# A change to a kernel

A Trainium2 kernel in raw Bass. Each change is traced through the code before it is run; then its result is given, and at the end why.

## The inputs

From the reference program:

~~~python
D_MODEL = 2048
BATCH = 1
SEQ = 512
DEPTH = 1
GRID_W = 64
NA_HEADS = 16
NA_HEAD_DIM = 64
NA_WIDTH = NA_HEADS * NA_HEAD_DIM
NA_WIN_ROWS = 8
NA_WIN_COLS = 16
NA_QBLOCK_COLS = 16
NA_KBLOCK_COLS = NA_QBLOCK_COLS + NA_WIN_COLS
ML_HEADS = 4
ML_HEAD_DIM = 256
ML_WIDTH = ML_HEADS * ML_HEAD_DIM
ML_CHUNK = 128
CONV_WIDTH = 3
D_FF = 5504
LN_EPS = 1e-5
NEG_BIG = -1e30
DEEPNORM_ALPHA = (2 * DEPTH) ** 0.25
DEEPNORM_BETA = (8 * DEPTH) ** -0.25
IN_SIZES = (3 * NA_WIDTH, ML_WIDTH, ML_WIDTH, ML_WIDTH, ML_WIDTH, 4 * ML_HEADS, 2 * D_MODEL)
IN_WIDTH = sum(IN_SIZES)
IN_SPLIT_POINTS = tuple(int(v) for v in np.cumsum(IN_SIZES)[:-1])
kernel_name = "hybrid_natten_mlstm_convglu_deepnorm"
_drawn_inputs = setup_inputs
def setup_inputs(seed: int = 0) -> dict:
    key = jax.random.key(seed)
    ks = jax.random.split(key, 20)
    f32 = jnp.float32
    nrm = lambda k, shape, sc: jax.random.normal(k, shape, f32) * sc
    L = DEPTH
    return {
        "x": nrm(ks[0], (BATCH, SEQ, D_MODEL), 1.0),
        "w_in": nrm(ks[1], (L, D_MODEL, IN_WIDTH), D_MODEL ** -0.5),
        "na_rpb": nrm(ks[2], (L, NA_HEADS, 2 * NA_WIN_ROWS - 1, 2 * NA_WIN_COLS - 1), 0.1),
        "ml_conv_w": nrm(ks[3], (L, CONV_WIDTH, 2 * ML_WIDTH), CONV_WIDTH ** -0.5),
        "ml_conv_b": nrm(ks[4], (L, 2 * ML_WIDTH), 0.02),
        "ml_igate_b": nrm(ks[5], (L, 2 * ML_HEADS), 0.1),
        "ml_fgate_b": jnp.linspace(3.0, 6.0, 2 * ML_HEADS, dtype=f32)[None, :] + nrm(ks[6], (L, 2 * ML_HEADS), 0.1),
        "ml_norm_w": 1.0 + nrm(ks[7], (L, ML_WIDTH), 0.1),
        "w_branch_na": nrm(ks[8], (L, NA_WIDTH, D_MODEL), NA_WIDTH ** -0.5),
        "w_branch_ml": nrm(ks[9], (L, ML_WIDTH, D_MODEL), ML_WIDTH ** -0.5),
        "w_out": nrm(ks[10], (L, D_MODEL, D_MODEL), D_MODEL ** -0.5 * DEEPNORM_BETA),
        "ln1_g": 1.0 + nrm(ks[11], (L, D_MODEL), 0.1),
        "ln1_b": nrm(ks[12], (L, D_MODEL), 0.02),
        "ffn_w_up": nrm(ks[13], (L, D_MODEL, 2 * D_FF), D_MODEL ** -0.5),
        "ffn_conv_w": nrm(ks[14], (L, CONV_WIDTH, D_FF), CONV_WIDTH ** -0.5),
        "ffn_conv_b": nrm(ks[15], (L, D_FF), 0.02),
        "ffn_w_down": nrm(ks[16], (L, D_FF, D_MODEL), D_FF ** -0.5 * DEEPNORM_BETA),
        "ln2_g": 1.0 + nrm(ks[17], (L, D_MODEL), 0.1),
        "ln2_b": nrm(ks[18], (L, D_MODEL), 0.02),
    }
def setup_inputs(seed=0):
    import zlib
    import numpy as np
    out = dict(_drawn_inputs(seed))
    spreads = {}
    factors = {'na_rpb': 8.0,
     'ml_conv_b': 8.0,
     'ml_igate_b': 46.005,
     'ml_norm_w': 3.755,
     'ln1_b': 2.775,
     'ffn_conv_b': 8.0,
     'ln2_b': 2.856}
    for name, (base, spread) in spreads.items():
        noise = np.random.default_rng([zlib.crc32(name.encode()), seed]).standard_normal(out[name].shape)
        drawn = base * np.exp(spread * noise) if base else spread * noise
        out[name] = __import__('jax').numpy.asarray(drawn.astype(out[name].dtype))
    for name, factor in factors.items():
        out[name] = (out[name] * factor).astype(out[name].dtype)
    return out
~~~

## The kernel

This version passes the check below. Parts that the changes do not touch are left out, as marked.

~~~python
import math
import numpy as np
import concourse.bass as bass
from concourse import mybir
from contextlib import ExitStack
F32 = mybir.dt.float32
F32R = mybir.dt.float32r
ACT = mybir.ActivationFunctionType
ALU = mybir.AluOpType
AX = mybir.AxisListType
P = 128
S = 512
D = 2048
KB = D // P
TT = S // P
# ... lines 16 to 26 left out
ML_H = 4
# ... lines 28 to 45 left out
U_ML = 0
U_NA = U_ML + ML_H * 24
# ... lines 48 to 59 left out
LAST_UNIT = [max(n for n, (b, _, _) in enumerate(BRANCH) if b == m) for m in range(KB)]
OPS = (2, 3, 4, 0, 5, 6, 1)
BANK = (0, 2, 1, 0, 1, 2, 1)
PRODUCT_BANK = (0, 4, 2, 0, 2, 4, 2)
# ... lines 64 to 69 left out
LN_COLS = 256
# ... lines 71 to 105 left out
def do(hooks, u):
    for step in hooks.get(u, ()):
        step()
def plus(*all_hooks):
    out = {}
    for hooks in all_hooks:
        for u, steps in hooks.items():
            out.setdefault(u, []).extend(steps)
    return out
def build(nc, x, w_in, na_rpb, ml_conv_w, ml_conv_b, ml_igate_b, ml_fgate_b, ml_norm_w, w_bna, w_bml,
          w_out, ln1_g, ln1_b, w_up, ffn_conv_w, ffn_conv_b, w_down, ln2_g, ln2_b, consts, out):
    ctx = ExitStack()
    with ctx:
# ... lines 119 to 129 left out
        xt_hi, xt_lo, x_f32 = x_hl[:, 0, :, :], x_hl[:, 1, :, :], x_hl[:, :, :, :].bitcast(F32)
# ... lines 131 to 135 left out
        row_a = sb("row_a", [ML_H, 2, 4, S], 128 * K)
# ... lines 137 to 141 left out
        ex = sb("ex", [ML_H, 2, S], 100 * K)
# ... lines 143 to 153 left out
        vtok_hi = sb("vtok_hi", [P, TT, 258], 176 * K, F32R)
# ... lines 155 to 177 left out
        gq = [[sb(f"gq{n}{q}", [P, 8, P], at * K) for q, at in enumerate(row)]
              for n, row in enumerate(((0, 8, 12, 4), (197, 176, 189, 193)))]
        gw_tiles = [sb(f"gw{n}", [P, 2, 8, P], at * K, F32R) for n, at in enumerate((16, 24, 160))]
        y_raw = [sb(f"y_raw{n}", [P, 4, S], at * K) for n, at in enumerate((168, 181, 64, 72))]
        namask = sb("namask", [P, NJ, 256], 189 * K)
        mb = sb("mb", [P, 8, 256], 160 * K)
        mh = [sb(f"mh{n}", [P, 7, 2, 256], at * K, F32R) for n, at in enumerate((168, 136))]
        mg = [sb(f"mg{n}", [P, 2, S], at * K) for n, at in enumerate((192, 184))]
        mt = sb("mt", [P, 2, S], 196 * K)
        opw = [sb(f"opw{n}", [P, W_PAIRS, 2, 256], at * K, F32R) for n, at in enumerate(W_OP_AT)]
        w_region = [sb(f"w_region{n}", [P, W_PAIRS, 512], at * K) for n, at in enumerate(W_REGION_AT)]
# ... lines 189 to 193 left out
        hs = [sb(f"hs{n}", [P, 8, 256], at * K) for n, at in enumerate((24, 160, 8))]
        quad = [[sb(f"quad{n}{q}", [P, 8, P], (at + 4 * q) * K) for q in range(4)] for n, at in enumerate((144, 168))]
# ... lines 196 to 207 left out
        region = [sb(f"region{n}", [P, PAIRS, 512], at * K) for n, at in enumerate(REGION_AT)]
# ... lines 209 to 211 left out
        x_hi = [sb(f"x_hi{n}", [P, S], at[0] * K, F32R) for n, at in enumerate(X_AT)]
        x_lo = [sb(f"x_lo{n}", [P, S], at[1] * K, F32R) for n, at in enumerate(X_AT)]
        p5b = sb("p5b", [P, 2, 512], 106 * K)
        u2b = sb("u2b", [P, 2, 512], 122 * K)
        racc = [[sb(f"racc{h}{n}", [P, 2, 512], at * K) for n, at in enumerate(row)] for h, row in enumerate(RES_AT)]
# ... lines 217 to 240 left out
        def ml_bank(h, c):
            return 2 * ((3 * h + c) % 2)
# ... lines 243 to 259 left out
        def bank_halves(bank):
            return ps[:, bank, :].rearrange("p (a t) -> p a t", a=2)
# ... lines 262 to 279 left out
        def w_place(n):
            step, rest = divmod(n, 14)
# ... lines 282 to 288 left out
        def left_piece(m):
            if m in (2, 5):
                cols = slice(1024 * (m == 5), 1024 * (m == 5) + 1024)
# ... lines 292 to 294 left out
        def down_place(n):
            step, rest = divmod(n - N_UP - N_LEFT, 21)
# ... lines 297 to 312 left out
        ps = ctx.enter_context(nc.psum_tensor("ps", [P, 8, 512], F32))
# ... lines 314 to 316 left out
        w_quad_in = [sem(f"w_quad_in{n}") for n in range(5)]
        t1_in = [sem(f"t1_in{n}") for n in range(2)]
        gq_in, gt1_in = quad_in, t1_in
        a_op_in = [sem(f"a_op_in{n}") for n in range(7)]
        res_piece_in = [sem(f"res_piece_in{n}") for n in range(4)]
        w_hi_ready, w_lo_ready, unit_used = sem("w_hi_ready"), sem("w_lo_ready"), sem("unit_used")
        names = """cols_done cols_ps const_in conv_a conv_b conv_sg mark e_done em_row exp_fx bank_read free_v gate_rows
            gb_bc gb_in op_hi op_lo op_used t_formed seed_done p5_copied u2_copied c11_done c21_done
            c22_done c12_done conv_done gelu_done mul_done ah_out left_done left_free p5_added
            u2_added y_rows h_evac s_formed a_hi_done a_lo_done hn_out hx_in gx_in h_scaled h_out
            h_own hn_cols_a hn_cols_v hn_done hn_rows ht_ps ident_in link_conv link_mg link_ml
            link_na link_wo link_gates ln_hn ln_std ln_var log_fx mask_in mix_done na_qk_done na_qk_hi na_v7 na_v_done na_vt_ps neg_fx pool_set
            out_done p_done pad_out par_done par_in par_ps pexp_done pt_done pt_ps pv_done pv_free
            qk_done qk_hi_done qk_lo_done qkt_done r_in rmask_done rows_a rscr_out s_done
            smx_done std_done sw_hi_done sw_lo_done table_in v_lo_done var_done vtok_done vtr_done
# ... lines 332 to 337 stand in the diff
        LATER = {"y_stored": ("par_in", 176), "xs_formed": ("xt_ps", 16), "xs_hi_done": ("xt_hi_done", 16), "xs_lo_done": ("xt_lo_done", 16),
                  "g_formed": ("wg_lo_done", 2), "g_hi": ("gate_rows", 2), "g_lo": ("cols_ps", 1), "g_used": ("par_done", 1),
                  "g_seed": ("wg_hi_done", 2), "g_p5": ("em_row", 1), "g_u2": ("exp_fx", 1), "g_u3": ("log_fx", 1),
                  "g_low": ("neg_fx", 1), "g_c22": ("rows_a", 1), "g_c12": ("cols_done", 1), "g_na_sum": ("par_ps", 1),
                  "g_ml_sum": ("pool_set", 5), "y_gated": ("std_done", ML_H), "g_na_sg": ("rmask_done", 4), "g_ml_sg": ("var_done", 4)}
        s.update({n: s[first] for n, (first, _) in LATER.items()})
        FROM = {n: count for n, (_, count) in LATER.items()}
        STARTS_AT_ONE = """w_done qk_done vtr_done y_mul pv_done na_vt_ps mix_done qkt_done pv_free
            free_v bank_read na_qk_done yna_h""".split()
        class Chain:
            def __init__(self, eng, semaphore):
                self.eng, self.sem, self.base, self.k = eng, semaphore, 0, 0
            def loop(self, base):
                self.base, self.k = base, 0
            def __call__(self, instruction):
# ... lines 353 to 358 left out
        def _(sp):
# ... lines 360 to 466 left out
            def spill(p):
                sp.wait_ge(s["a_lo_done"], 16 + p + 1)
                sp.dma_start(a_dram[p], ah[:, :, :, :].rearrange("p o h t -> p (o h t)").bitcast(F32)).then_inc(s["ah_out"], 16)
# ... lines 470 to 476 left out
            rows = lambda j: slice(j * P, (j + 1) * P)
            sp.wait_ge(s["op_lo"], N_W + 7 * (FB - 1))
            sp.dma_start(left_a[:, :, :], w_down[0][LEFT * P:(LEFT + 2) * P, :].rearrange("(b p) c -> p b c", p=P)).then_inc(loaded(5), 16)
            sp.wait_ge(s["ah_out"], 16 * PAIRS * NGROUP)
# ... lines 481 to 504 left out
        def _(pool):
# ... lines 506 to 543 left out
            pool.memset(row_a[:, :, :, :], 0.0).then_inc(s["pool_set"], 1)
# ... lines 545 to 547 left out
            pool.wait_ge(s["rows_a"], 1)
# ... lines 549 to 659 left out
            for c in range(4):
                pool.wait_ge(s["hn_cols_a"], c + 1)
                pool.wait_ge(s["hn_cols_v"], c + 1)
                for a in range(2):
                    cs = slice(a * 1024 + c * LN_COLS, a * 1024 + (c + 1) * LN_COLS)
                    pool.dma_start(hn_dram.rearrange("(t p) c -> p t c", p=P)[:, :, cs], res[:, :, cs]).then_inc(s["hn_out"], 16)
# ... lines 666 to 672 left out
            def load_chunk(c):
                n, t = c // 4, c % 4
                cs, rows = slice(n * 256, (n + 1) * 256), slice(t * P, (t + 1) * P)
# ... lines 676 to 682 left out
                pool.dma_start(hx[:, :], hn_dram[rows, cs]).then_inc(s["hx_in"], 16)
            def store_chunk(c):
                n, t = c // 4, c % 4
                cs, rows = slice(n * 256, (n + 1) * 256), slice(t * P, (t + 1) * P)
                pool.wait_ge(s["h_scaled"], c + 1)
                pool.dma_start(h_dram[rows, cs], hx[:, :]).then_inc(s["h_out"], 16)
# ... lines 689 to 707 left out
            pool.wait_ge(s["ah_out"], 16 * PAIRS * NGROUP)
# ... lines 709 to 734 left out
        def _(act):
            def hi(ub, u8, k):
                if isinstance(ub, int) and (ub < U_MG <= ub + k or ub + k >= U_END):
                    return
                act.wait_ge(weights_in[k % RAW], (u8 + k // RAW + 1) * 16)
                act.wait_ge(unit_used, ub + k + 1)
                nc.scalar.activation(whi[:, k % HL, :], raw[:, k % RAW, :], ACT.Copy).then_inc(w_hi_ready, 1)
            for n, (kb, blocks) in enumerate(X_PIECES):
                cs = slice(kb * P, (kb + blocks) * P)
                act.dma_start(x_tok[:, :, cs], x[0].rearrange("(t p) c -> p t c", p=P)[:, :, cs]).then_inc(x_in[n], 16)
            for n in range(8):
                for kb in range(2 * n, 2 * n + 2):
                    act.wait_ge(s["xt_ps"], kb + 1)
                    nc.scalar.activation(xt_hi[:, kb, :], ps[:, 4 + kb % 4, :], ACT.Copy).then_inc(s["xt_hi_done"], 1)
# ... lines 749 to 756 left out
            def log1p_exp():
                act.wait_ge(s["neg_fx"], 1)
                nc.scalar.activation(ex[:, :, :], ex[:, :, :], ACT.Exp).then_inc(s["exp_fx"], 1)
                act.wait_ge(s["exp_fx"], 1)
                nc.scalar.activation(ex[:, :, :], ex[:, :, :], ACT.Ln, bias=1.0).then_inc(s["log_fx"], 1)
            def exp_minus_m():
                act.wait_ge(s["rows_a"], 1)
                nc.scalar.activation(ex[:, :, :], mrow[:, :, :], ACT.Exp, scale=-1.0).then_inc(s["em_row"], 1)
            def ml_projections(h, hooks, first=0):
                ub, u8 = h * 24 + U_ML, h * 3 + U_ML // 8
                for u in range(24):
                    if u >= first:
                        hi(ub, u8, u + HL)
                    if u in (8, 16):
                        c = u // 8 - 1
                        for b in range(2):
                            act.wait_ge(s["qk_done"], h * 4 + (2 * c + b + 2))
                            nc.scalar.activation((qt_hi, kt_hi)[c][:, b, :], (qt, kt)[c][:, b, :], ACT.Copy).then_inc(s["qk_hi_done"], 1)
                    if u % 8 == 7:
                        c = u // 8
                        act.wait_ge(unit_used, ub + (8 * (c + 1) + HL))
                        if c < 2:
                            for b in range(2):
                                blk = h * 2 + (8 * c + b)
                                act.wait_ge(s["qk_done"], h * 4 + ((1 + b if c else 0) + 1))
                                act.wait_ge(s["qkt_done"], h * 4 + 1)
                                nc.scalar.activation(cv[:, b, :], ps[:, ml_bank(h, c) + b, :], ACT.Identity,
                                                     scale=par[:, bass.ds(blk + (PAR_MLW + 16), 1)],
                                                     bias=par[:, bass.ds(blk + PAR_MLB, 1)]).then_inc(s["conv_a"], 1)
                            for b in range(2):
                                act.wait_ge(s["conv_b"], h * 4 + (2 * c + b + 1))
                                nc.scalar.activation(sg[:, b, :], cv[:, b, :], ACT.Sigmoid).then_inc(s["conv_sg"], 1)
                        else:
                            act.wait_ge(s["vtr_done"], h + 1)
                            nc.scalar.activation(vt[:, :, :], ps[:, ml_bank(h, c):ml_bank(h, c) + 2, :], ACT.Copy).then_inc(s["free_v"], 1)
                    do(hooks, u)
            def mlstm(h):
                def v_token_major():
                    act.wait_ge(s["vtr_done"], h + 2)
                    act.wait_ge(s["pv_done"], h * 4 + 1)
                    nc.scalar.activation(vtok_hi[:, :, 0:256], ps[:, 4:6, :].rearrange("p b (t c) -> p (b t) c", t=2),
                                         ACT.Copy).then_inc(s["vtok_done"], 1)
                def decay(c):
# ... lines 800 to 804 left out
                    for n, (d, tc, dist, slot) in enumerate(work):
                        src = rmask if dist == 0 else rbc
                        e = nc.scalar.activation(wmat[:, d, slot * P:(slot + 1) * P], src[:, d, tc * P:(tc + 1) * P], ACT.Exp,
                                                 bias=bias_s[:, bass.ds(h + ((d * 4 + c) * 4 + dist) * 4, 1)])
# ... lines 809 to 821 left out
            ml_projections(0, {4: [gate_weights], 6: [lambda: act.wait_ge(s["par_done"], 1)], 8: [gate_copy], 10: [log1p_exp], 18: [exp_minus_m]}, first=4)
            for h in range(ML_H - 1):
                ml_projections(h + 1, mlstm(h))
            def na_v(i, hooks, first_out=3):
                ub, u8 = i * 24 + U_NA, i * 3 + U_NA // 8
                for u in range(8):
                    hi(ub, u8, u + HL)
# ... lines 829 to 835 left out
                    do(hooks, u)
            def na_qk(i, pr, hooks):
                ub, u8 = i * 24 + U_NA, i * 3 + U_NA // 8
                b0 = (2, 0)[pr]
                for u in range(8):
                    hi(ub, u8, 8 + 8 * pr + u + HL)
# ... lines 842 to 851 left out
                    do(hooks, u)
# ... lines 853 to 856 left out
            def softmax(i, pr, at):
# ... lines 858 to 867 left out
                return {at + 1: [lambda: exps(0)], at + 2: [lambda: exps(1)], at + 5: [lambda: pt_copy(0)],
                        min(at + 6, 7): [lambda: pt_copy(1)]} if at < 2 else \
                    {at + 1: [lambda: exps(0)], at + 2: [lambda: exps(1)], 7: [lambda: pt_copy(0), lambda: pt_copy(1)]}
            def y_out(i, pr, bank=4):
                act.wait_ge(s["ypv_done"], i * 2 + (pr + 1))
                act.wait_ge(s["y_stored"], FROM["y_stored"] + 16 * (ML_H + 2 * i + pr))
                nc.scalar.activation(by_strip(y_stage[:, :]), strips(ps[:, bank, :])[:, :, :, ::-1],
# ... lines 875 to 878 left out
            def gate_hi(n):
                step, i = divmod(n, 7)
# ... lines 881 to 902 left out
            na_qk(0, 1, plus({1: [lambda: v7_copy(0)]}, softmax(0, 0, 2)))
            for i in range(1, 4):
                sums = range(3 * i - 3, min(3 * i, 8))
                na_v(i, plus({0: [lambda: y_out(i - 1, 0)]}, softmax(i - 1, 1, 1)))
                na_qk(i, 0, plus({1: [lambda: y_out(i - 1, 1)], 3: [lambda: v7_copy(i)]},
                                 {2 * n + 1: [lambda k=k: x_sums_hi(k)] for n, k in enumerate(sums)}))
                na_qk(i, 1, plus(softmax(i, 0, 0), {6: [lambda: gate_hi(0), lambda: gate_hi(1)]} if i == 3 else {}))
# ... lines 910 to 931 left out
            def gate_lows(step):
                act.wait_ge(s["g_used"], FROM["g_used"] + 7 * step + 7)
                act.wait_ge(s["g_c22"], FROM["g_c22"] + step + 1)
                nc.scalar.activation(gate_tile(step), gate_pair(step, slice(256, 512)), ACT.Copy).then_inc(s["g_low"], 1)
# ... lines 936 to 948 left out
            hooks = plus({1: [lambda: y_out(3, 0)]}, {4: tail[1], 9: tail[2], 8: tail[5], 13: tail[6]}, {15: [lambda: y_out(3, 1, 6)]},
                         {7 * (GS - 1) + i: [lambda j=j: y_hi(j) for j in js] for i, js in ((4, (0,)), (5, (1, 2)), (6, (3,)))})
            for step in range(GS):
                for i in range(7):
# ... lines 953 to 969 left out
                    do(hooks, n)
# ... lines 971 to 994 left out
            def operand_hi(n):
# ... lines 996 to 1005 left out
                elif n < N_UP:
                    step, i = divmod(n - N_W, 7)
# ... lines 1008 to 1143 left out
            def ah_hi(p):
                act.wait_ge(s["s_formed"], 16 + p + 1)
                if p:
                    act.wait_ge(s["ah_out"], 16 * p)
# ... lines 1148 to 1208 left out
                act.wait_ge(s["ln_hn"], 1 + h + 1)
                for n in range(4):
                    for t in range(2):
                        tt = 2 * h + t
                        e = nc.scalar.activation(racc[h][n][:, t, :], racc[h][n][:, t, :], ACT.Identity, scale=rstd[:, tt:tt + 1],
                                                 bias=nmu[:, tt:tt + 1])
                    e.then_inc(s["hn_rows"], 1)
            for n in range(BIAS_DMAS):
                act.wait_ge(a_op_in[n], 16 * (W_GROUPS + NGROUP + 1))
                act.dma_start(out_rows(0, n), racc[0][n][:, :, :]).then_inc(s["out_done"], 16)
        @block.vector
        def _(dve):
            def lo(ub, k):
                if isinstance(ub, int) and (ub < U_MG <= ub + k or ub + k >= U_END):
                    return
# ... lines 1224 to 1229 stand in the diff
                    nc.vector.tensor_tensor(xt_lo[:, kb, :], ps[:, 4 + kb % 4, :], xt_hi[:, kb, :].bitcast(F32),
                                            ALU.subtract).then_inc(s["xt_lo_done"], 1)
                lo(U_ML, n)
            glink = Chain(dve, s["link_gates"])
            def columns():
                dve.wait_ge(s["par_ps"], 1)
                for i, w in enumerate((PAR_B1 + 16, 2 * FB, 2 * FB)):
                    ins = nc.vector.tensor_copy(par[:, PAR_OFF[i]:PAR_OFF[i] + w], ps[:, 7, i * P:i * P + w])
                ins.then_inc(s["par_done"], 1)
            def gate_weights():
                dve.wait_ge(s["wg_hi_done"], 1)
                dve.wait_ge(s["ident_in"], 16)
                nc.vector.tensor_tensor(apart(wg_hl, 1), together(wg), apart(wg_hl, 0).bitcast(F32), ALU.subtract).then_inc(s["wg_lo_done"], 1)
                dve.wait_ge(s["pool_set"], 5)
                nc.vector.tensor_tensor(fold[:, 0:P - ML_H], ident[:, 0:P - ML_H], ident[:, ML_H:P], ALU.add).then_inc(s["wg_lo_done"], 1)
            def gate_inputs():
# ... lines 1246 to 1248 left out
                for d in range(2):
                    i_rows, f_rows = slice(32 * d, 32 * d + ML_H), slice(64 + 32 * d, 64 + 32 * d + ML_H)
# ... lines 1251 to 1253 left out
                nc.vector.scalar_tensor_tensor(ex[:, :, :], fx[:, :, :], -1.0, fx[:, :, :], ALU.mult, ALU.min).then_inc(s["neg_fx"], 1)
            def log_sigmoid():
                dve.wait_ge(s["log_fx"], 1)
                glink(nc.vector.scalar_tensor_tensor(lf[:, :, :], fx[:, :, :], 0.0, ex[:, :, :], ALU.min, ALU.subtract))
# ... lines 1258 to 1261 left out
            def chunk_sums(d):
                for c in range(4):
                    cs = slice(c * P, (c + 1) * P)
                    ins = nc.vector.tensor_tensor_scan(way(bl[:, d, cs], d), ones4[:, :], way(lf[:, d, cs], d), 0.0, ALU.mult, ALU.add)
                glink(ins)
                glink(nc.vector.tensor_tensor(row_a[:, d, 0, :], li[:, d, :], bl[:, d, :], ALU.subtract))
            def exponents(d, dist):
                for c in range(4):
                    tc = c + dist if d == 0 else c - dist
                    if 0 <= tc < 4:
                        mid = tc - 1 if d == 0 else tc + 1
                        at = mid * P + P - 1 if d == 0 else mid * P
                        cs = slice(c * P, (c + 1) * P)
                        ins = nc.vector.tensor_scalar(row_a[:, d, dist, cs], row_a[:, d, dist - 1, cs], bl[:, d, at:at + 1], None, ALU.add)
                glink(ins)
            def decay_rows():
                for d in range(2):
                    ins = nc.vector.tensor_tensor(rrow[:, d, :], bl[:, d, :], mrow[:, d, :], ALU.subtract)
                ins.then_inc(s["rows_a"], 1)
            def exponent_columns():
                dve.wait_ge(s["cols_ps"], 1)
                nc.vector.tensor_copy(bias_s[:, :], ps[:, 4, 0:160])
                nc.vector.memset(vtok_lo[:, :, 256:258].bitcast(F32), 0.0)
                nc.vector.memset(vtok_hi[:, :, 256:258].bitcast(F32), 1.0).then_inc(s["cols_done"], 1)
            gate_hooks = {4: [columns], 5: [gate_weights], 9: [gate_inputs], 11: [log_sigmoid, lambda: running_max(0)],
# ... lines 1287 to 1290 left out
                          16: [decay_rows], 21: [exponent_columns]}
# ... lines 1292 to 1294 left out
            def ml_projections(h, hooks, first=0):
                ub = h * 24 + U_ML
                clink.loop(h * 4)
                for u in range(24):
                    if u >= first:
                        lo(ub, u + HL)
                    if u in (8, 16):
                        c = u // 8 - 1
                        for b in range(2):
                            dve.wait_ge(s["qk_hi_done"], h * 4 + (2 * c + b + 1))
                            nc.vector.tensor_tensor((qt_lo, kt_lo)[c][:, b, :], (qt, kt)[c][:, b, :],
                                                    (qt_hi, kt_hi)[c][:, b, :].bitcast(F32), ALU.subtract).then_inc(s["qk_lo_done"], 1)
                    if u in (7, 15):
                        c = u // 8
                        for b in range(2):
                            blk = h * 2 + (8 * c + b)
                            pb = ps[:, ml_bank(h, c) + b, :]
                            dve.wait_ge(s["conv_a"], h * 4 + (2 * c + b + 1))
                            clink(nc.vector.scalar_tensor_tensor(cv[:, b, 1:S], pb[:, 0:S - 1], par[:, bass.ds(blk + PAR_MLW, 1)],
                                                                 cv[:, b, 1:S], ALU.mult, ALU.add))
                            nc.vector.scalar_tensor_tensor(cv[:, b, 0:S - 1], pb[:, 1:S], par[:, bass.ds(blk + (PAR_MLW + 32), 1)],
                                                           cv[:, b, 0:S - 1], ALU.mult, ALU.add).then_inc(s["conv_b"], 1)
                        for b in range(2):
                            dve.wait_ge(s["conv_sg"], h * 4 + (2 * c + b + 1))
                            if b == 0:
                                dve.wait_ge(s["qkt_done"], h * 4 + 1)
                            nc.vector.scalar_tensor_tensor((qt, kt)[c][:, b, :], cv[:, b, :], (1.0, 256 ** -0.5)[c], sg[:, b, :],
                                                           ALU.mult, ALU.mult).then_inc(s["qk_done"], 1)
                    do(hooks, u)
            def mlstm(h):
# ... lines 1325 to 1343 left out
                def v_low():
                    dve.wait_ge(s["vtok_done"], h + 1)
                    nc.vector.tensor_tensor(vtok_lo[:, :, 0:256], ps[:, 4:6, :].rearrange("p b (t c) -> p (b t) c", t=2),
                                            vtok_hi[:, :, 0:256].bitcast(F32), ALU.subtract).then_inc(s["v_lo_done"], 1)
# ... lines 1348 to 1392 left out
            ml_projections(0, gate_hooks, first=4)
            dve.wait_ge(s["const_in"], 16)
            for h in range(ML_H - 1):
                ml_projections(h + 1, mlstm(h))
            nlink = Chain(dve, s["link_na"])
            NA_LINKS = 8
            def na_units(ub, n, hooks):
                for u in range(8):
                    lo(ub, 8 * n + u + HL)
                    do(hooks, u)
            def softmax(i, pr, at):
# ... lines 1404 to 1427 left out
                return {at: [lambda: shifted(0)], at + 1: [lambda: shifted(1)], at + 2: [lambda: divided(0)],
                        at + 3: [lambda: divided(1)]}
# ... lines 1430 to 1459 left out
            def gate_lo(n):
# ... lines 1461 to 1463 left out
                step, i = divmod(n, 7)
# ... lines 1465 to 1471 left out
            na_units(U_NA, 2, plus({0: [lambda: qk_low(0, 0, 0), lambda: qk_low(0, 0, 1)]}, softmax(0, 0, 2), both(0, 1)))
            for i in range(1, 4):
                ub = i * 24 + U_NA
                sums = range(3 * i - 3, min(3 * i, 8))
                na_units(ub, 0, softmax(i - 1, 1, 1))
                na_units(ub, 1, plus({2 * n: [lambda k=k: x_sums(k)] for n, k in enumerate(sums)}, both(i, 0),
                                     {2 * n + 1: [lambda k=k: x_sums_lo(k)] for n, k in enumerate(sums)}))
                na_units(ub, 2, plus(softmax(i, 0, 0), {7: [lambda: gate_lo(0)]} if i == 3 else {}, both(i, 1)))
# ... lines 1480 to 1504 left out
            def na_sum(step):
                dve.wait_ge(s["g_low"], FROM["g_low"] + step + 1)
                nc.vector.tensor_tensor(gate_tile(step), gate_tile(step), gate_pair(step, slice(0, 256)), ALU.add).then_inc(s["g_na_sum"], 1)
# ... lines 1508 to 1527 left out
            hooks = plus({2: tail[0], 4: tail[2], 6: tail[1], 9: tail[3]},
                         {7 * (GS - 1) + i: [lambda j=j: y_lo(j) for j in js] for i, js in ((5, (0,)), (6, (1,)))})
            for step in range(GS):
                for i in range(7):
# ... lines 1532 to 1546 left out
                    do(hooks, n)
# ... lines 1548 to 1558 left out
            def mix(m):
                b0, gates = 2 * (m % 4), mg[m % 2]
# ... lines 1561 to 1565 left out
                nc.vector.tensor_tensor(mt[:, 0, :], ps[:, b0 + 1, :], gates[:, 0, :], ALU.mult)
                link(nc.vector.tensor_tensor(mt[:, 1, :], ps[:, b0, :], gates[:, 1, :], ALU.mult))
# ... lines 1568 to 1578 left out
            for n, (m, _, _) in enumerate(BRANCH):
# ... lines 1580 to 1603 left out
            def operand_lo(n):
# ... lines 1605 to 1609 left out
                elif n < N_UP:
                    step, i = divmod(n - N_W, 7)
# ... lines 1612 to 1835 left out
                        sums((step - 3) // 2)
                    if i in (3, 6) and 3 <= step < 35:
                        residual(step - 3, i == 6)
            left_lo(0)
            c22(FB - 1)
            left_lo(1)
            operand_lo(N_UP)
            c12(FB - 1)
            operand_lo(N_UP + 1)
            gate_sum(FB - 1)
            val_sum(FB - 1)
            operand_lo(N_UP + 2)
            conv(FB - 1)
            product(FB - 1)
            dve.wait_ge(s["mul_done"], FB)
# ... lines 1851 to 1857 stand in the diff
                for h in range(2):
                    b0 = LEFT_BANK[n] + 2 * h
                    ins = nc.vector.scalar_tensor_tensor(racc[h][n][:, :, :], racc[h][n][:, :, :], ALPHA, ps[:, b0:b0 + 2, :], ALU.mult, ALU.add)
                ins.then_inc(s["left_free"], 1)
            operand_lo(N_UP + 3)
            operand_lo(N_UP + 4)
            left_add(1)
            left_add(0)
            operand_lo(N_UP + 5)
            def down_form(step, j, pc):
                first, size = PIECES[pc]
                q11, q12, q22, q21 = [region[r][:, first:first + size, :] for r in REGIONS[step]]
                if j == 0:
                    a, b, op = q12, q11, ALU.add
                elif j == 1:
# ... lines 1873 to 1955 left out
            def half_norm(h):
# ... lines 1957 to 1959 left out
                ts = slice(2 * h, 2 * h + 2)
# ... lines 1961 to 1964 left out
            def y_rows(h, n):
                cs = slice(n * 512, (n + 1) * 512)
                r = racc[h][n][:, :, :]
                dve.wait_ge(s["hn_rows"], 4 * h + n + 1)
                scaled = nc.vector.tensor_tensor(r, r, g2b[:, cs].unsqueeze(1).to_broadcast([P, 2, 512]), ALU.mult)
# ... lines 1970 to 1973 left out
                nc.vector.tensor_tensor(r, r, b2b[:, cs].unsqueeze(1).to_broadcast([P, 2, 512]), ALU.add).then_inc(s["y_rows"], 1)
            half_norm(0)
            c21_down(N_STEPS - 1)
            stats(1, 2, s["c21_done"], N_C + N_STEPS)
            dve.wait_ge(s["gb_bc"], 32)
            y_rows(0, 0)
            half_norm(1)
            for h, n in ((0, 1), (0, 2), (0, 3), (1, 0), (1, 1), (1, 2), (1, 3)):
                y_rows(h, n)
        @block.tensor
        def _(pe):
            mm = nc.tensor.matmul
            def transpose(o, i, rows=P):
                return nc.tensor.transpose(o, i, ident[0:rows, 0:rows])
            def unit_ready(ub, k):
                pe.wait_ge(w_lo_ready, ub + k + 1 + RAW)
            def three(o, a_hi, a_lo, b_hi, b_lo, first, last):
# ... lines 1991 to 1997 stand in the diff
                        cols = slice((2 * kk + o) * P, (2 * kk + o + 1) * P)
# ... lines 1999 to 2004 stand in the diff
                for kk in range(4):
                    kb = 4 * kq + kk
                    cols = slice(kk * P, (kk + 1) * P)
                    last = three(o, whi[:, k % HL, cols], wlo[:, k % HL, cols], act_hi[:, kb, :], act_lo[:, kb, :],
                                 kb == 0, kb == n_kb - 1)
                last.then_inc(unit_used, 1)
            def one_by_four(ub, k, kb, n_kb, bank, act_hi, act_lo, tile_done=None):
                unit_ready(ub, k)
                for t in range(TT):
                    ts = slice(t * P, (t + 1) * P)
                    last = three(ps[:, bank + t, :], act_hi[:, kb, ts], act_lo[:, kb, ts],
                                 whi[:, k % HL, :], wlo[:, k % HL, :], kb == 0, kb == n_kb - 1)
                    if tile_done and t < TT - 1:
                        last.then_inc(tile_done, 1)
                last.then_inc(unit_used, 1)
            def x_columns(n):
                for kb in range(2 * n, 2 * n + 2):
                    for piece, (first, _) in enumerate(X_PIECES):
                        if kb == first:
                            pe.wait_ge(x_in[piece], 16)
                    if kb >= 4:
                        pe.wait_ge(s["xt_lo_done"], kb - 3)
                    for t in range(TT):
                        last = transpose(ps[:, 4 + kb % 4, t * P:(t + 1) * P], x_tok[:, t, kb * P:(kb + 1) * P])
                    last.then_inc(s["xt_ps"], 1)
            def columns():
                pe.wait_ge(s["par_in"], 16 * 11)
                pe.wait_ge(s["xt_lo_done"], KB)
                for i, w in enumerate((PAR_B1 + 16, 2 * FB, 2 * FB)):
                    last = transpose(ps[:, 7, i * P:i * P + w], prow[0:w, i, :], w)
                last.then_inc(s["par_ps"], 1)
            def gates():
                pe.wait_ge(s["wg_lo_done"], 1)
                pe.wait_ge(s["par_done"], 1)
                for kb in range(KB):
                    mm(ps[:, 4, :], wg_hl[:, kb, :], xt_hi[:, kb, :], start=kb == 0, stop=False)
                    last = mm(ps[:, 4, :], wg_hl[:, kb, :], xt_lo[:, kb, :], start=False, stop=kb == KB - 1)
                last.then_inc(s["gate_rows"], 1)
            def fold_gates():
# ... lines 2044 to 2062 stand in the diff
                        pe.wait_ge(s["free_v"], h + 1)
                    elif h or c:
# ... lines 2065 to 2071 stand in the diff
                    pe.wait_ge(s["free_v"], h + 2)
                    pe.wait_ge(s["y_mul"], h * 2 + 1)
                    for b in range(2):
                        for c in range(TT):
                            last = transpose(ps[:, 4 + c // 2, (c % 2) * 256 + b * P:(c % 2) * 256 + (b + 1) * P],
                                             vt[:, b, c * P:(c + 1) * P])
                    last.then_inc(s["vtr_done"], 1)
                def scores(c):
                    if c == 0:
                        pe.wait_ge(s["qk_lo_done"], h * 4 + 4)
                        pe.wait_ge(s["pv_free"], h * 4 + 1)
                    if c >= 2:
                        pe.wait_ge(s["w_done"], h * 4 + c)
                    for b in range(2):
                        cs = slice(c * P, (c + 1) * P)
                        last = three(ps[:, 6 + c % 2, :], kt_hi[:, b, cs], kt_lo[:, b, cs], qt_hi[:, b, :], qt_lo[:, b, :],
                                     b == 0, b == 1)
                    last.then_inc(s["qkt_done"], 1)
                def values(tc):
# ... lines 2091 to 2095 left out
                        pe.wait_ge(s["pv_free"], h * 4 + tc)
                    for d in range(2):
                        cs = list(range(tc + 1)) if d == 0 else list(range(tc, 4))
                        for c in cs:
                            slot = FWD_AT[c] + tc - c if d == 0 else BWD_AT[c] + tc
                            block = slice(slot * P, (slot + 1) * P)
                            last = three(ps[:, b0 + d, 0:258], wmat_hi[:, d, block], wmat_lo[:, d, block],
                                         vtok_hi[:, c, :], vtok_lo[:, c, :], c == cs[0], c == cs[-1])
                    last.then_inc(s["pv_done"], 1)
                def y_feature_major():
                    pe.wait_ge(s["hn_done"], h + 1)
                    for b in range(2):
                        for tc in range(4):
                            last = transpose(ps[:, 4 + b, tc * P:(tc + 1) * P], htok[:, tc, b * P:(b + 1) * P])
                        last.then_inc(s["yps_done"], 1)
# ... lines 2111 to 2119 stand in the diff
            def na_v(i, hooks):
                for k in range(8):
                    if k % 4 == 0:
                        if isinstance(i, int):
                            pe.wait_ge(s["conv_b"], 4 * ML_H)
                        else:
                            pe.wait_ge(s["na_qk_done"], i * 4 + k // 4)
                    four_by_one(i * 24 + U_NA, k, k % 4, KB, ps[:, k // 4, :], xt_hi, xt_lo)
                    do(hooks, k)
            def na_qk(i, pr, hooks):
                for k in range(8):
                    if pr and k % 4 == 0:
                        pe.wait_ge(s["na_v_done"], i * 2 + (k // 4 + 1))
                    four_by_one(i * 24 + U_NA, 8 + 8 * pr + k, k % 4, KB, ps[:, (2, 0)[pr] + k // 4, :], xt_hi, xt_lo)
                    do(hooks, k)
# ... lines 2135 to 2144 left out
            def attend(i, pr, at):
                def na_scores():
# ... lines 2147 to 2149 left out
                    for j in range(NJ):
                        queries = slice(P * j, P * (j + 1))
                        keys = slice(ROWS * KSTART[j], ROWS * KSTART[j] + 256)
                        for q, k, first in ((qk_hi, qk_hi, True), (qk_hi, qk_lo, False), (qk_lo, qk_hi, False)):
                            for hh in range(2):
                                hp = slice(64 * hh, 64 * hh + 64)
                                last = mm(ps[:, 4 + 2 * hh + j // 2, (j % 2) * 256:(j % 2) * 256 + 256],
# ... lines 2157 to 2165 left out
                return {at: [na_scores], at + 4: [lambda: probabilities(0)], at + 5: [lambda: probabilities(1)]}
            def na_values(i, pr, bank=4):
                pe.wait_ge(s["pt_done"], i * 4 + (2 * pr + 2))
                for j in range(NJ):
                    tiles = ((0, 1), (4, 5), (5, 6), (2, 3))[j]
                    for half in range(2):
                        for hh in range(2):
                            last = mm(ps[64 * hh:64 * hh + 64, bank, j * P:(j + 1) * P],
# ... lines 2174 to 2180 left out
            na_qk(0, 1, plus({0: [lambda: v_tiles(0)]}, attend(0, 0, 2)))
            with pe.Fori(1, 4) as i:
                na_v(i, plus({0: [lambda: na_values(i - 1, 0)]}, attend(i - 1, 1, 1)))
                na_qk(i, 0, {1: [lambda: na_values(i - 1, 1)], 2: [lambda: v_tiles(i)]})
                na_qk(i, 1, attend(i, 0, 0))
            def gate_block(n, k, part):
                step, i = divmod(n, 7)
                bank, a = gate_bank(step, BANK[i]), x_op(OPS[i], k)
                if part == 0:
                    return mm(bank_halves(bank), gw(n)[:, 0, k, :], a, start=i < 2 and k == 0, stop=False, skip_group_check=True)
                return mm(ps[:, bank, 0:256], gw(n)[:, 1, k, :], a[:, 0, :], start=False, stop=k == 7, skip_group_check=True)
            na_values(3, 0)
            tail = attend(3, 1, 0)
            hooks = plus({0: tail[0], 5: tail[4], 10: tail[5]}, {12: [lambda: na_values(3, 1, 6)]})
            for step in range(GS):
                for i in range(7):
# ... lines 2197 to 2220 left out
                    do(hooks, n)
# ... lines 2222 to 2237 left out
            def add_three(o, a_hi, a_lo, b_hi, b_lo, first, last):
                mm(o, a_hi, b_hi, start=first, stop=False, skip_group_check=True)
                mm(o, a_hi, b_lo, start=False, stop=False, skip_group_check=True)
                return mm(o, a_lo, b_hi, start=False, stop=last, skip_group_check=True)
            for step in range(W_STEPS):
                for i in range(7):
                    o, bank = OPS[i], PRODUCT_BANK[i]
                    for pc in range(2):
# ... lines 2246 to 2261 left out
                        for kk in range(2):
                            k = 2 * pc + kk
                            for t in range(2):
                                ts = slice(t * P, (t + 1) * P)
                                last = add_three(ps[:, bank + t, :], opw[o][:, k, 0, ts], opw[o][:, k, 1, ts],
                                                 dw[:, n % 3, 0, kk, :], dw[:, n % 3, 1, kk, :], i < 2 and k == 0, k == W_PAIRS - 1)
                        last.then_inc(s["op_used"], 1)
            def spin(count):
                w = uw[:, N_W % 3, 0, :, :]
                for _ in range(count):
                    mm(ps[:, 0, :], w[:, 0, :], w[:, 0:4, :].rearrange("p k c -> p (k c)"), start=True, stop=True, skip_group_check=True)
# ... lines 2273 to 2287 left out
            def up_block(n, k, part):
                step, i = divmod(n - N_W, 7)
                bank, a = 3 * (step % 2) + BANK[i], aop[:, OPS[i], k, :, :]
                if part == 0:
                    return mm(ps[:, bank, :], uw[:, n % 3, 0, k, :], a.rearrange("p h t -> p (h t)"),
                              start=i < 2 and k == 0, stop=False, skip_group_check=True)
                return mm(ps[:, bank, 0:256], uw[:, n % 3, 1, k, :], a[:, 0, :], start=False, stop=k == 7, skip_group_check=True)
            pe.wait_ge(s["op_lo"], N_W + 2)
            for k in range(8):
                if k >= 5:
                    for _ in range(8):
                        mm(ps[:, 4, :], uw[:, N_W % 3, 0, k - 1, :], aop[:, OPS[0], k - 1, :, :].rearrange("p h t -> p (h t)"),
# ... lines 2300 to 2330 left out
            def left_tiles(n, b, q, kk):
                for t in range(TT):
                    ts = slice(t * P, (t + 1) * P)
                    last = three(ps[:, LEFT_BANK[n] + t, :], x_hi[b][:, ts], x_lo[b][:, ts], dw[:, q % 3, 0, kk, :], dw[:, q % 3, 1, kk, :],
                                 b == 0, b == 2)
                return last
            for m in range(N_LEFT):
# ... lines 2338 to 2350 left out
                if m in (2, 5):
                    first_n, last_n = ((1, 0), (2, 3))[m == 5]
                    left_tiles(first_n, 2, q, first_n % 2).then_inc(s["left_done"], 1)
# ... lines 2354 to 2358 left out
            for step in range(N_STEPS):
                for i in range(7):
                    o, bank = OPS[i], PRODUCT_BANK[i]
                    for pc in range(3):
# ... lines 2363 to 2379 left out
                        for kk in range(size):
                            k = first + kk
                            for t in range(2):
                                ts = slice(t * P, (t + 1) * P)
                                last = add_three(ps[:, bank + t, :], aopb[o][:, k, 0, ts], aopb[o][:, k, 1, ts],
                                                 dw[:, q % 3, 0, kk, :], dw[:, q % 3, 1, kk, :], i < 2 and k == 0, k == PAIRS - 1)
# ... lines 2386 to 2417 left out
~~~

## The check

Each version is built for the chip and then run in the instruction-level simulator with its race detector on. The run must end, and the outputs must be finite and agree with the reference within bounds. A version can fail by a data race, a semaphore race, a deadlock, NaN or inf, wrong values, a read of memory that it has not written, or a refusal by the build. The simulator fills memory that was never written with NaN and refuses most reads of bytes that still belong to an earlier tile.

## Change 1, to the kernel above

~~~diff
--- before.py
+++ after.py
@@ -332,6 +332,7 @@
             w_done wg_hi_done wg_in wg_lo_done m_out xt_hi_done xt_lo_done xt_ps y_mul
             yhi_done ylo_done yna_h yps_done ypv_done""".split()
         s = {n: sem(n) for n in names}
+        s["warm"] = s["left_done"]
         g_out = (s["ident_in"], x_in[0])
         g_in, y_in = (s["wg_in"], s["mask_in"]), (s["const_in"], s["rscr_out"], s["pad_out"], s["gb_in"])
         Y_FROM = (16, 16, 48, 64)
@@ -1224,6 +1225,7 @@
                 dve.wait_ge(w_hi_ready, ub + k + 1)
                 nc.vector.tensor_tensor(wlo[:, k % HL, :], raw[:, k % RAW, :], whi[:, k % HL, :].bitcast(F32),
                                         ALU.subtract).then_inc(w_lo_ready, 1)
+            nc.vector.memset(vtok_hi[:, 0:2, 0:256].bitcast(F32), 0.0).then_inc(s["warm"], 1)
             for n in range(8):
                 for kb in range(2 * n, 2 * n + 2):
                     dve.wait_ge(s["xt_hi_done"], kb + 1)
@@ -1851,7 +1853,7 @@
             left_lo(2)
             def left_add(n):
                 if n in (1, 2):
-                    dve.wait_ge(s["left_done"], n)
+                    dve.wait_ge(s["left_done"], 1 + n)
                 else:
                     dve.wait_ge(s["op_used"], N_UP + (3 if n == 0 else 6))
                 dve.wait_ge(res_piece_in[n], 64)
@@ -1991,7 +1993,7 @@
                 mm(o, a_hi, b_hi, start=first, stop=False)
                 mm(o, a_hi, b_lo, start=False, stop=False)
                 return mm(o, a_lo, b_hi, start=False, stop=last)
-            def two_by_two(ub, k, ko, bank, act_hi, act_lo):
+            def two_by_two(ub, k, ko, bank, act_hi, act_lo, between=None):
                 unit_ready(ub, k)
                 for kk in range(2):
                     for o in range(2):
@@ -1999,6 +2001,8 @@
                         kb = 2 * ko + kk
                         last = three(ps[:, bank + o, :], whi[:, k % HL, cols], wlo[:, k % HL, cols],
                                      act_hi[:, kb, :], act_lo[:, kb, :], kb == 0, kb == KB - 1)
+                        if between and not (kk and o):
+                            between(2 * kk + o)
                 last.then_inc(unit_used, 1)
             def four_by_one(ub, k, kq, n_kb, o, act_hi, act_lo):
                 unit_ready(ub, k)
@@ -2044,19 +2048,19 @@
                 pe.wait_ge(s["wg_hi_done"], 2)
                 pe.wait_ge(s["wg_lo_done"], 2)
                 mm(ps[:, 4, :], fold[:, :], gate_parts[:, :], start=True, stop=True).then_inc(s["gate_rows"], 1)
-            def exponent_columns():
-                pe.wait_ge(s["rows_a"], 1)
-                pe.wait_ge(s["em_row"], 1)
-                for d in range(2):
-                    for c in range(4):
-                        cs = slice(c * P, (c + 1) * P)
-                        for dist in range(4):
-                            at = ((d * 4 + c) * 4 + dist) * 4
-                            transpose(ps[:, 4, at:at + 4], row_a[:, d, dist, cs], ML_H)
-                        at = 128 + (d * 4 + c) * 4
-                        last = transpose(ps[:, 4, at:at + 4], ex[:, d, cs], ML_H)
-                last.then_inc(s["cols_ps"], 1)
-            def ml_projections(h, hooks, ahead={}):
+            def exponent_columns(n):
+                if n == 0:
+                    pe.wait_ge(s["rows_a"], 1)
+                    pe.wait_ge(s["em_row"], 1)
+                d, c = divmod(n, 4)
+                cs = slice(c * P, (c + 1) * P)
+                for dist in range(4):
+                    at = (n * 4 + dist) * 4
+                    transpose(ps[:, 4, at:at + 4], row_a[:, d, dist, cs], ML_H)
+                last = transpose(ps[:, 4, 128 + n * 4:132 + n * 4], ex[:, d, cs], ML_H)
+                if n == 7:
+                    last.then_inc(s["cols_ps"], 1)
+            def ml_projections(h, hooks, ahead={}, within={}):
                 ub = h * 24 + U_ML
                 for c in range(3):
                     if c == 1:
@@ -2065,7 +2069,7 @@
                         pe.wait_ge(s["conv_b"], h * 4 + c)
                     for k in range(8):
                         do(ahead, 8 * c + k)
-                        two_by_two(ub, 8 * c + k, k, ml_bank(h, c), xt_hi, xt_lo)
+                        two_by_two(ub, 8 * c + k, k, ml_bank(h, c), xt_hi, xt_lo, within.get(8 * c + k))
                         do(hooks, 8 * c + k)
             def mlstm(h):
                 def v_token_major():
@@ -2111,9 +2115,14 @@
                 return {0: [v_token_major, lambda: scores(0)], 1: [lambda: scores(1)], 3: [lambda: scores(2)], 4: [lambda: scores(3)],
                         7: [lambda: values(0)], 8: [lambda: values(1)], 9: [lambda: values(2)], 10: [lambda: values(3)],
                         14: [y_feature_major]}
+            pe.wait_ge(s["warm"], 1)
+            for _ in range(9):
+                mm(ps[:, 3, 0:256], vtok_hi[:, 0, 0:128], vtok_hi[:, 1, 0:256], start=True, stop=True)
+                mm(ps[:, 3, 256:512], vtok_hi[:, 0, 0:128], vtok_hi[:, 1, 0:256], start=True, stop=True)
             pe.wait_ge(s["ident_in"], 16)
-            ml_projections(0, {8: [gates], 9: [fold_gates], 20: [exponent_columns]},
-                           plus({0: [lambda: x_columns(0)]}, {k: [lambda k=k: x_columns(k + 1)] for k in range(7)}, {7: [columns]}))
+            ml_projections(0, {8: [gates], 9: [fold_gates]},
+                           plus({0: [lambda: x_columns(0)]}, {k: [lambda k=k: x_columns(k + 1)] for k in range(7)}, {7: [columns]}),
+                           {21 + u: lambda n, u=u: exponent_columns(3 * u + n) if 3 * u + n < 8 else None for u in range(3)})
             pe.wait_ge(s["cols_done"], 1)
             for h in range(ML_H - 1):
                 ml_projections(h + 1, mlstm(h))
~~~

### Trace

1. The hunks in order.
   - Names: `s["warm"]` becomes a second name for `s["left_done"]`.
   - DVE start: a memset of `vtok_hi[:, 0:2, 0:256]` to 0.0 (bitcast F32) that increments `warm` by 1.
   - `left_add`: the wait on `left_done` goes from `n` to `1 + n`, for n in (1, 2).
   - `two_by_two`: a parameter `between`, called after tiles 0, 1 and 2 of a unit.
   - `exponent_columns`: split into eight calls n = 0..7. It touches bank 4, `row_a`, `ex` and `cols_ps`.
   - `ml_projections`: a dict `within`, keyed by unit.
   - PE start: a wait on `warm`, then 18 matmuls into bank 3. The call for h = 0 drops hook 20 and gets `within` for units 21 to 23.

2. Counts on the shared semaphore. The memset adds 1. PE adds 1 at m = 2 (`first_n` = 1) and 1 at m = 5 (`first_n` = 2), through `.then_inc(s["left_done"], 1)`. The values are therefore 1, 2 and 3. `left_add(1)` waits for 2 and `left_add(2)` waits for 3, so each still means that its tiles ended. Could PE's `wait_ge(s["warm"], 1)` be met by another increment? The only others are PE's own, issued after that wait, so only the memset can meet it. Could DVE's wait for 2 be met early? The memset gives 1, and the second unit needs PE's m = 2 matmul. `left_done` is neither in `LATER` nor in `STARTS_AT_ONE`, so no preset or third user appears there. The other printed text has no `left_done` wait. Any in omitted lines cannot be judged.

3. Legality of the memset. The operand is SBUF, 128 partitions, 2 x 256 fp32, inside [P, 4, 258]. The later `nc.vector.memset(vtok_hi[:, :, 256:258].bitcast(F32), 1.0)` has the same form, and its bytes are read by the `values` matmuls as F32R. The columns are disjoint from 0:256. Zero is exact in the rounded format.

4. Legality of the warm matmuls. The stationary operand is `vtok_hi[:, 0, 0:128]`, 128 x 128. The moving operand is `vtok_hi[:, 1, 0:256]`. The output is `ps[:, 3, 0:256]` or `256:512`, each within one 2 KiB bank. Rows 0 and 1 of the middle dimension, columns 0:256, are exactly what the memset wrote, so no unwritten byte is read. The result is 0, hence no NaN.

5. Does bank 3 belong to anyone at that time? For h = 0, `ml_bank` gives 0, 2, 0 for c = 0, 1, 2. Banks 2 and 3 are first used at c = 1, unit 8. `x_columns` writes banks 4 to 7 and `columns` writes bank 7. Unit 8 opens bank 3 with `kb == 0` as start over all 512 columns, which clears the bits of the whole bank and overwrites. The Trainium skill's PSUM page says that a `first_mm` matmul clears the bits of the bank and overwrites its own elements. Each warm matmul is start and stop in one, so the second start cuts no open group. Both writers are PE, and matmuls complete in program order. The engine readers of bank 3 are conv at u = 15, behind unit completion.

6. Reuse of the `vtok_hi` bytes. The next writer is ACT's `v_token_major`, which waits `vtr_done` ≥ h + 2. The counter starts at 1, so for h = 0 it needs PE's increment of `vtr_done`. That increment is on PE after the warm matmuls, and those follow the memset through `warm`. Both the WAR and the WAW are ordered. Does another buffer live at 176 K early? `vtok_hi` is 4128 bytes from 176 K, and the memset touches about its first 2056. `gq11` at 176 K belongs to the gate phase. `y_raw0` at 168 K is 8 K and ends at 176 K. The addresses of `x_tok`, `raw` and `prow` are left out. An overlap with `x_tok` would race with the opening DMA. Nothing printed shows one or excludes it.

7. The split of the transposes. `between(2 * kk + o)` runs for (0,0), (0,1) and (1,0), so n = 0, 1, 2. Unit 21 gives columns calls 0, 1, 2. Unit 22 (u = 1) gives 3, 4, 5. Unit 23 (u = 2) gives 6 and 7, and 8 is filtered by `< 8`. The default argument `u=u` binds properly. All eight run once, and n = 7 carries `cols_ps`. Old `at` for d = 1, c = 2, dist = 3 is ((6)*4+3)*4 = 108; the new one, n = 6, is (24+3)*4 = 108. The `ex` columns are 128 + 24 = 152 to 156 both ways. Calls 1 to 7 need no waits since call 0 waits on the same queue.

8. Does `last` still carry `unit_used`? In `two_by_two`, `last` is local and set by `three`. Tile 3 has no `between` after it, so the increment sits on the final matmul. The inner `last` in `exponent_columns` is a separate local.

9. Deadlock. DVE at u = 21 issues its `lo`, then waits for `cols_ps`, which now comes inside unit 23. The prologue gives `lo` 0..7 and `first=4` continues at `u + HL`, so HL is 4. PE needs `lo` 23 for unit 23, issued by DVE at u = 19, and `lo` 22 at u = 18. Both are earlier than the wait. `lo` 25, at u = 21, needs ACT's `hi` 25, which needs unit 21 finished. Unit 21 waits `rows_a` and `em_row`. `rows_a` comes at DVE u = 16, whose `lo` 20 needs unit 16. `em_row` comes at ACT u = 18, whose `hi` 22 needs unit 18. All lie before 21, so no cycle arises. ACT at u = 23 needs every unit of h = 0 finished, and PE does not wait for `cols_done` until after those units.

10. Bank 4 in units 21 to 23. The gate rows were read before `rows_a`, since that data flows from them. The copy to `bias_s` waits `cols_ps`, so no engine reads bank 4 while PE writes there by any printed line. Unit tiles in c = 2 go to banks 0 and 1, so their open accumulation bits stay intact. The next PE writer of bank 4 stands behind `pe.wait_ge(s["cols_done"], 1)`.

11. Do `row_a` and `ex` live long enough? Their reads end up to three units later than before. Printed DVE and ACT code writes neither between u = 16 or 18 and that point; later DVE work follows the `cols_ps` wait in program order. Gates of loads that reuse 128 to 144 K or 100 to 104 K are in omitted lines, so a load gated by `unit_used` cannot be excluded.

12. Weighing. Counts, indices, banks and waits agree on every printed path. The riskiest new access is the early write of `vtok_hi`, whose reuse is closed by `act.wait_ge(s["vtr_done"], h + 2)`, with the early tenant of 176 K unprinted. The forecast is that the version passes. If it fails, a data race over aliased SBUF would be the likeliest form.

Verdict before the run: it passes the check (chance of passing: 83 in 100).

### Result

The version passed the check. It also gave the right result on a Trainium2 chip.

## Why change 1 passed

A near version failed with a semaphore race:

~~~text
SemaphoreRace: Activation (I-4932) waits for semaphore $171 ah_out >= 16, which can be met part-way through SP (I-1232) (incremented it to 17): on hardware the wait may pass before all of it has landed.
~~~

From that version to this one:

~~~diff
--- before.py
+++ after.py
@@ -333,5 +333,5 @@
             yhi_done ylo_done yna_h yps_done ypv_done""".split()
         s = {n: sem(n) for n in names}
-        s["warm"] = s["ah_out"]
+        s["warm"] = s["left_done"]
         g_out = (s["ident_in"], x_in[0])
         g_in, y_in = (s["wg_in"], s["mask_in"]), (s["const_in"], s["rscr_out"], s["pad_out"], s["gb_in"])
@@ -1854,5 +1854,5 @@
             def left_add(n):
                 if n in (1, 2):
-                    dve.wait_ge(s["left_done"], n)
+                    dve.wait_ge(s["left_done"], 1 + n)
                 else:
                     dve.wait_ge(s["op_used"], N_UP + (3 if n == 0 else 6))
~~~

The easiest place to break it is the borrowed semaphore. The memset adds 1 through `s["warm"]` to a counter that lives on, so every later wait on that counter is one too low unless it is rebased. Two facts hold it.

`s["warm"] = s["left_done"]` picks a counter whose other printed increments are PE matmuls, one at m = 2 and one at m = 5. `dve.wait_ge(s["left_done"], 1 + n)` moves the waits to 2 and 3, so each still means that its own tiles ended.

The near version had `s["warm"] = s["ah_out"]`. There `spill` adds 16 by DMA, and ACT waits `act.wait_ge(s["ah_out"], 16 * p)`, 16 at p = 1. The memset's 1 plus 15 of the DMA's 16 parts already makes 16, while the full count is 17. The message says this: "can be met part-way through SP (I-1232) (incremented it to 17)". That DMA is likely `spill(0)`. The deciding rule comes from the message and the Trainium skill's DMA page: only the full increment means that all data landed.

The early use of bank 3 and of `vtok_hi` is harmless. Unit 8 reopens bank 3 with a start, and ACT's rewrite waits for `vtr_done`, which follows the warm matmuls on PE.

The trace in hindsight. The forecast was right. Step 2 decided it: counts 1, 2 and 3 against waits for 2 and 3, with only the memset able to meet `wait_ge(s["warm"], 1)`. Steps 2, 6, 10 and 11 rested in part on omitted lines: other uses of `left_done`, the early tenants near 176 K, writers of bank 4, and loads over `row_a` and `ex`. The clean run under the race detector closes those doubts for the simulator; the right result on the chip agrees. Step 12 ranked aliased SBUF as the likeliest failure; the near version broke at its borrowed semaphore, `ah_out`, through the kind of count that step 2 checked for `left_done`.

To carry over. When a new compute increment borrows an existing semaphore, check whether DMAs also increment it and add the offset to every later wait. An extra 1 on a DMA counter, ordered neither after the wait nor after the increments that it counts, lets a wait for 16 pass with one part of the transfer outstanding.
